# A change to a kernel

A Trainium2 kernel in raw Bass. Each change is traced through the code before it is run; then its result is given, and at the end why.

## The inputs

From the reference program:

~~~python
D_MODEL = 1024
BATCH = 1
SEQ = 256
DEPTH = 1
CHUNK = 64
Q_BLOCK = 128
EPS = 1e-6
DIFF_HEADS = 8
DIFF_DH = 64
DIFF_W = DIFF_HEADS * 2 * DIFF_DH
CH_HEADS = 8
CH_DH = 64
CH_W = CH_HEADS * CH_DH
CH_LEFT = 8
REL_CLIP = 128
PEER_HEADS = 8
PEER_NKEYS = 128
PEER_NEXP = PEER_NKEYS * PEER_NKEYS
PEER_DKEY = 128
PEER_TOPK = 16
PEER_BLOCK = 128
IN_SIZES = (DIFF_W, DIFF_W, DIFF_W, CH_W, CH_W, CH_W, D_MODEL, D_MODEL)
IN_COLS = sum(IN_SIZES)
IN_SPLITS = tuple(int(s) for s in np.cumsum(IN_SIZES)[:-1])
D_MIX = D_MODEL
D_LRU = D_MIX // 2
LRU_BLOCKS = 8
LRU_BLOCK = D_LRU // LRU_BLOCKS
CONV_WIDTH = 4
LRU_C = 8.0
N_HEADS = 8
N_KV_HEADS = 2
GQA_GROUP = N_HEADS // N_KV_HEADS
HEAD_DIM = (D_MIX - D_LRU) // N_HEADS
D_ATTN = N_HEADS * HEAD_DIM
WINDOW = 128
BLOCK_Q = 128
D_FF = 2816
RMS_EPS = 1e-6
D_IN = 2 * D_LRU + (N_HEADS + 2 * N_KV_HEADS) * HEAD_DIM
MASK_VALUE = -1e30
_drawn_inputs = setup_inputs
def setup_inputs(seed=0):
    out = dict(first_inputs(seed))
    for name, value in second_inputs(seed + 1).items():
        if name != "x":
            out[name + "_2"] = value
    return out
def setup_inputs(seed=0):
    import zlib
    import numpy as np
    out = dict(_drawn_inputs(seed))
    spreads = {}
    factors = {'b_gate': 8.0,
     'diff_lk1': 2.829,
     'diff_lq2': 2.92,
     'diff_subln_w': 4.194,
     'chunk_rel_bias': 5.658,
     'norm2_w': 8.0,
     'peer_wq': 2.976,
     'peer_keys': 2.977,
     'peer_u': 3.327,
     'peer_v': 2.956,
     'conv_b_2': 3.366,
     'b_rg_2': 42.749,
     'b_ig_2': 22.072,
     'sinks_2': 2.871,
     'ffn2_post_g_2': 3.737}
    for name, (base, spread) in spreads.items():
        noise = np.random.default_rng([zlib.crc32(name.encode()), seed]).standard_normal(out[name].shape)
        drawn = base * np.exp(spread * noise) if base else spread * noise
        out[name] = __import__('jax').numpy.asarray(drawn.astype(out[name].dtype))
    for name, factor in factors.items():
        out[name] = (out[name] * factor).astype(out[name].dtype)
    return out
~~~

## The kernel

This version passes the check below. Parts that the changes do not touch are left out, as marked.

~~~python
import numpy as np
import concourse.bass as bass
import concourse.mybir as mybir
from contextlib import ExitStack
F32 = mybir.dt.float32
F32R = mybir.dt.float32r
BF16 = mybir.dt.bfloat16
I32 = mybir.dt.int32
U32 = mybir.dt.uint32
ALU = mybir.AluOpType
ACT = mybir.ActivationFunctionType
AX = mybir.AxisListType
P = 128
T = 256
TT = T // P
D = 1024
KD = D // P
EPS = 1e-6
HEADS = 8
SUB = 64
# ... lines 21 to 23 left out
LT = 4
CONV = 4
MASKED = -1e30
LAM_INIT = 0.8 - 0.6
CW = 2048
RAW = 2
RING = 4
# ... lines 31 to 34 left out
CH = {}
NCH = 0
for _name, _n in _sizes:
    CH[_name] = NCH
# ... lines 39 to 42 left out
UN = {}
_n0 = 0
for _name, _n in _usizes:
    UN[_name] = _n0
# ... lines 47 to 49 left out
QW = NKEY // QG
# ... lines 51 to 54 left out
def build_program(nc, A, out):
    ctx = ExitStack()
    with ctx:
        def sem(name):
            return ctx.enter_context(nc.semaphore(name))
        def sb(name, shape, dt=F32, at=ctx):
            return at.enter_context(nc.sbuf_tensor(name, shape, dt))
        raw = sb("raw", [P, RAW, CW])
        wh = sb("wh", [P, RING, CW], F32R)
        wl = sb("wl", [P, RING, CW], F32R)
        resid = sb("resid", [P, TT, D])
        xh = sb("xh", [P, KD, T], F32R)
        xl = sb("xl", [P, KD, T], F32R)
# ... lines 68 to 87 left out
        junk = sb("junk", [P, D], at=st)
        st1 = ExitStack()
        gate = sb("gate", [P, 16, T], at=st1)
        oc = sb("oc", [P, TT, 4, P], at=st1)
# ... lines 92 to 94 left out
        subw = sb("subw", [P, P], at=st1)
        bgate = sb("bgate", [P, 16], at=st1)
        sso = sb("sso", [P, 16], at=st1)
        so = [sb(f"so{k}", [P, 16], I32 if k == 0 else F32, at=st1) for k in range(5)]
        s_sb = sb("s_sb", [P, 2, 2, T], at=st1)
        p_sb = sb("p_sb", [P, 2, 2, T], at=st1)
        pT = sb("pT", [P, 2, 4, P], at=st1)
# ... lines 102 to 163 left out
        gr = sb("gr", [P, LT, T], at=st1)
# ... lines 165 to 168 left out
        bd = sb("bd", [P, 2, LT, P], at=st1)
        cols = sb("cols", [P, 9, LT], at=st1)
        lsg = sb("lsg", [P, 6, LT], at=st1)
        ones = sb("ones", [P, P], at=st1)
# ... lines 173 to 175 left out
        wv = sb("wv", [P, T], at=st1)
# ... lines 177 to 191 left out
        acc = ctx.enter_context(nc.psum_tensor("acc", [P, 4, 512], F32))
        ub = ctx.enter_context(nc.psum_tensor("ub", [P, 2, 512], F32))
        mb = ctx.enter_context(nc.psum_tensor("mb", [P, 2, 512], F32))
        raw_in = [sem(f"raw_in{k}") for k in range(RAW)]
        w_high = sem("w_high")
        w_low = sem("w_low")
        c_done = sem("c_done")
        u_free = sem("u_free")
        c_read = sem("c_read")
        t_in = sem("t_in")
# ... lines 202 to 220 left out
        dve = sem("dve")
        at_sc = sem("at_sc")
        at_b = sem("at_b")
        at_sk = sem("at_sk")
        nd_ok = sem("nd_ok")
        nh_ok = sem("nh_ok")
        at_ex = sem("at_ex")
        at_a = sem("at_a")
        at_t = sem("at_t")
# ... lines 230 to 235 stand in the diff
        sk_ps = sem("sk_ps")
        sk_sb = sem("sk_sb")
        tk_x = sem("tk_x")
        tk_e = sem("tk_e")
        ix_in = sem("ix_in")
        ix_ps = sem("ix_ps")
        ix_sb = sem("ix_sb")
        ix_l = sem("ix_l")
        iota_ok = sem("iota_ok")
# ... lines 245 to 280 left out
        def _(sp):
# ... lines 282 to 285 left out
            def load(c, slot):
                sp.wait_ge(w_low, c - RAW + 1)
                sp.dma_start(raw[:, slot, :],
                             stream[bass.ds(c, 1)].rearrange("a p n -> p (a n)")).then_inc(raw_in[slot], 16)
# ... lines 290 to 300 left out
        def _(pool):
# ... lines 302 to 319 left out
            pool.dma_start(subw[:, :], A["subln"].to_broadcast([P, P])).then_inc(par1, 16)
            pool.dma_start(bgate[:, :], A["b_gate"]).then_inc(par1, 16)
# ... lines 322 to 342 left out
            def load(n, k):
                pool.wait_ge(a_l, n - 3)
                pool.sem_inc(pool_go, 1)
                pool.dma_start(hid[:, k, :, :].rearrange("p a b -> p (a b)"),
                               hidden[bass.ds(n, 1)].rearrange("a p n -> p (a n)")).then_inc(fetch[k], 16)
# ... lines 348 to 387 left out
            pool.memset(ones[:, :], 1.0).then_inc(x2_sb, 1)
            pool.memset(bd[:, :, :, :], 0.0).then_inc(pool_c, 1)
# ... lines 390 to 406 left out
        def _(act):
            def split(c, slot):
                act.wait_ge(raw_in[slot % RAW], arrived(c, slot))
                if not isinstance(c, int) or c >= RING:
                    act.wait_ge(c_done, c - RING + 1)
                act.copy(wh[:, slot, :], raw[:, slot % RAW, :]).then_inc(w_high, 1)
# ... lines 413 to 415 left out
            def ahead(c):
                if isinstance(c, int) and c + AHEAD < NCH:
                    split(c + AHEAD, (c + AHEAD) % RING)
            def ahead_at(c, cmod):
                split(c + AHEAD, (cmod + AHEAD) % RING)
# ... lines 421 to 427 left out
            def read_acc(dst, stage, banks=4):
                act.wait_ge(c_done, CH[stage] + dict(_sizes)[stage])
                for b in range(banks):
                    tt, nb = (b // 2, b % 2) if banks == 4 else (b, 0)
                    last = act.copy(dst[:, tt, nb * 512:nb * 512 + 512], acc[:, b, :])
# ... lines 433 to 435 left out
            def squares(src_of, scratch, ready=True, nh=None):
                for tt in range(TT):
# ... lines 438 to 440 left out
                    if not ready and tt == 1 and nh is not None:
# ... lines 442 to 450 left out
            def acc_of(tt):
                return acc[:, 2 * tt:2 * tt + 2, :].rearrange("p a b -> p (a b)")
            def scaled(dst):
                nrs[0] += 1
                act.wait_ge(rs_ok, nrs[0])
                act.activation(dst[:, 1, :], dst[:, 1, :], ACT.Copy, scale=rstd[:, 1:2]).then_inc(t_in, 1)
            act.wait_ge(x_in, 16)
            squares(resid_of, junk, ready=False)
# ... lines 459 to 461 left out
            transposed(xh, xl, KD)
            split(AHEAD - 1, AHEAD - 1)
            for j in range(4):
                ahead(j)
                act.wait_ge(c_done, j + 1)
                act.copy(qkT[:, 2 * j:2 * j + 2, :],
                         ub[:, j % 2, :].rearrange("p (a b) -> p a b", a=2)).then_inc(u_free, 1)
            with act.Fori(1, 3) as i:
                for j in range(4):
                    ahead_at(i * 4 + j, j)
                    act.wait_ge(c_done, i * 4 + (j + 1))
                    act.copy(qkT[:, bass.ds(i * 8 + 2 * j, 2), :],
                             ub[:, j % 2, :].rearrange("p (a b) -> p a b", a=2)).then_inc(u_free, 1)
            for c in range(CH["vd"], CH["vd"] + 4):
                ahead(c)
            read_acc(vd, "vd")
            for c in range(CH["vc"], CH["vc"] + 2):
# ... lines 479 to 493 stand in the diff
                def exps(n):
                    b = n % 2
                    nk = P * (1 + b)
                    act.wait_ge(at_b, n0 + n + 1)
                    for r in range(2):
                        act.activation(pb_[:, b, r, 0:nk], sb_[:, b, r, 0:nk], ACT.Exp,
                                       bias=mx_[:, b, r:r + 1], scale=-1.0,
                                       accum_out=r_[:, b, r:r + 1]).then_inc(at_ex, 1)
                    if sink:
                        for r in range(2):
                            act.activation(es2[:, b, r:r + 1], sinkb[:, n // 2, r:r + 1], ACT.Exp,
                                           bias=mx_[:, b, r:r + 1]).then_inc(at_sk, 1)
                def turn(n):
                    b = n % 2
                    act.wait_ge(at_t, n0 + n + 1)
# ... lines 509 to 522 stand in the diff
                    exps(n)
                    if n >= 2:
                        output(n - 2)
                    if n >= 1:
                        turn(n - 1)
                    if beside is not None:
                        beside(n)
# ... lines 530 to 538 stand in the diff
                ahead(c)
            squares(resid_of, junk)
            scaled(y)
            transposed(xh, xl, KD)
            for u in range(4):
                ahead(CH["wq"] + u)
                act.wait_ge(c_done, CH["wq"] + u + 1)
                act.copy(pqT[:, 2 * u:2 * u + 2, :],
                         ub[:, (UN["wq"] + u) % 2, :].rearrange("p (a b) -> p a b", a=2)).then_inc(u_free, 1)
            for n in range(4):
                tt, k = n // 2, n % 2
                act.wait_ge(sk_ps, n + 1)
                for s in range(2):
                    last = act.copy(sc12[:, tt, 4 * k:4 * k + 4, s, :],
                                    acc[:, 2 * k + s, :].rearrange("p (a b) -> p a b", a=4))
                last.then_inc(sk_sb, 1)
            CU, CV = CH["pu"], CH["pv"]
            def hidden_step(n, nmod):
                ahead_at(n + CU, CU + nmod)
                act.wait_ge(c_done, n + (CU + 1))
                if not isinstance(n, int) or n >= 4:
                    act.wait_ge(spill[nmod % 4], (n - nmod % 4) * 4)
                act.activation(hid[:, nmod % 4, :, :].rearrange("p a b -> p (a b)"), ub[:, nmod % 2, :],
                               ACT.Gelu).then_inc(hd_g, 1)
            for n in range(TOPK_U):
                hidden_step(n, n)
                for tt in range(TT):
# ... lines 566 to 568 left out
                    if n == min(16 * tt + 17, TOPK_U - 1):
                        act.wait_ge(ix_ps, tt + 1)
                        for k, dst in enumerate((i1T, i2T)):
                            act.copy(dst[:, tt * P:tt * P + P], mb[:, tt, k * P:k * P + P])
                        act.copy(gT[:, 0, tt * P:tt * P + P], mb[:, tt, 2 * P:3 * P]).then_inc(ix_sb, 1)
            def spread(n, b, tok, qb):
                act.wait_ge(g_ps, n + 1)
                act.copy(G[:, qb * QW:qb * QW + QW, tok],
                         mb[:, b, 0:GT * QW].rearrange("p (t i) -> p i t", i=QW)).then_inc(g_sb, 1)
            for q in range(2):
                with act.Fori(0, 4) as i:
                    for j in range(4):
                        hidden_step(i * 4 + (TOPK_U + 16 * q + j), j)
                        for g in range(2):
                            spread(i * 8 + (GROUPS * q + 2 * j + g), g,
                                   bass.ds(i * (8 * GT) + (2 * j + g) * GT, GT), q)
            def high_step(n, nmod):
                act.wait_ge(hd_m, n + 1)
                if not isinstance(n, int) or n >= 2:
                    act.wait_ge(c_done, n + (CV - 1))
                act.copy(ah[:, nmod % 2, :, :], hid[:, nmod % 4, :, :]).then_inc(a_h, 1)
# ... lines 590 to 608 left out
            def ffn(gu, dn, nf):
# ... lines 610 to 613 left out
                def hidden(c, cmod, u, umod, n, b):
                    ahead_at(c, cmod)
                    act.wait_ge(c_done, c + 1)
                    if not isinstance(n, int) or n >= 2:
                        act.wait_ge(f_f, n - 1)
                    act.activation(fs[:, b, :], ub[:, umod % 2, 0:T], ACT.Silu).then_inc(f_s, 1)
# ... lines 620 to 626 left out
                act.wait_ge(c_done, CH[dn] + 11)
# ... lines 628 to 633 left out
            for u in range(7):
                ahead(CH["in2"] + u)
                act.wait_ge(c_done, CH["in2"] + u + 1)
                b = (UN["in2"] + u) % 2
                src = ub[:, b, :].rearrange("p (a b) -> p a b", a=2)
                if u < 2:
                    act.copy(xin[:, 2 * u:2 * u + 2, CONV - 1:], src).then_inc(u_free, 1)
                elif u < 4:
                    act.activation(gl[:, 2 * u - 4:2 * u - 2, :], src, ACT.Gelu_apprx_tanh).then_inc(u_free, 1)
                elif u < 6:
                    act.copy(q2T[:, 2 * u - 8:2 * u - 6, :], src).then_inc(u_free, 1)
                else:
                    act.copy(q2T[:, 4, :], src[:, 0, :]).then_inc(u_free, 1)
# ... lines 647 to 652 left out
            act.copy(v2[:, :, :], mb[:, :, 0:P]).then_inc(v2_sb, 1)
# ... lines 654 to 674 left out
            act.wait_ge(c_done, CH["wo"] + 4)
# ... lines 676 to 678 left out
        def _(v):
            steps = [0]
            def link(ins):
                steps[0] += 1
                ins.then_inc(dve, 1)
                v.wait_ge(dve, steps[0])
            def low(c, slot):
                v.wait_ge(w_high, c + 1)
                v.tensor_tensor(wl[:, slot, :], raw[:, slot % RAW, :], wh[:, slot, :].bitcast(F32),
                                ALU.subtract).then_inc(w_low, 1)
            def ahead(c):
                if c + AHEAD < NCH:
                    low(c + AHEAD, (c + AHEAD) % RING)
            def ahead_at(c, cmod):
                low(c + AHEAD, (cmod + AHEAD) % RING)
            def rsqrt(dst, src, ti, ta, tb):
                link(v.tensor_scalar(ti, src.bitcast(I32), 1, None, ALU.logical_shift_right))
                link(v.tensor_scalar(dst.bitcast(I32), ti, -1.0, float(0x5F3759DF), ALU.mult, ALU.add))
                for _ in range(3):
                    link(v.tensor_tensor(ta, dst, dst, ALU.mult))
                    link(v.scalar_tensor_tensor(tb, ta, -0.5, src, ALU.mult, ALU.mult))
                    link(v.scalar_tensor_tensor(dst, tb, 1.5, dst, ALU.add, ALU.mult))
            nwb = [0]
            def rms(src, dst, scratch, factor=1.0, width=D):
                for tt in range(TT):
                    ins = v.tensor_tensor_reduce(scratch, src[:, tt, :], src[:, tt, :], 1.0, 0.0,
# ... lines 705 to 713 left out
                for tt in range(TT):
                    last = v.scalar_tensor_tensor(dst[:, tt, :], src[:, tt, :], rstd[:, tt:tt + 1],
# ... lines 716 to 721 left out
            def go_transpose():
                v.engine_nop().then_inc(t_in, 2)
            nsq = [0]
            def weighted(src_of, dst, banks=False):
# ... lines 726 to 728 left out
                if banks:
                    v.tensor_tensor(dst[:, 1, :], src_of(1), wb[:, n % 2, :], ALU.mult).then_inc(half_ok, 1)
                    v.wait_ge(sq_ok, nsq[0] + 1)
                    last = v.tensor_tensor(dst[:, 0, :], src_of(0), wb[:, n % 2, :], ALU.mult)
                else:
                    for tt in range(TT):
                        last = v.tensor_tensor(dst[:, tt, :], src_of(tt), wb[:, n % 2, :], ALU.mult)
# ... lines 736 to 738 left out
                link(v.tensor_scalar(var[:, :], ssq[:, :], 1.0 / D, EPS, ALU.mult, ALU.add))
                rsqrt(rstd[:, :], var[:, :], nw_i[:, :], nw_a[:, :], nw_b[:, :])
# ... lines 741 to 743 left out
            def acc_of(tt):
                return acc[:, 2 * tt:2 * tt + 2, :].rearrange("p a b -> p (a b)")
            def norm(dst):
                weighted(resid_of, dst)
                v.engine_nop().then_inc(rs_ok, 1)
                v.tensor_scalar(dst[:, 0, :], dst[:, 0, :], rstd[:, 0:1], None, ALU.mult).then_inc(t_in, 1)
            nr = [0]
            def next_resid(ins):
                nr[0] += 1
                ins.then_inc(r_ok, 1)
            def add_norm(stage, scratch, factor=1.0):
                v.wait_ge(c_done, CH[stage] + dict(_sizes)[stage])
# ... lines 756 to 758 left out
                for tt in range(TT):
                    next_resid(v.scalar_tensor_tensor(resid[:, tt, :], scratch[:, tt, :], rstd[:, tt:tt + 1],
                                                      resid[:, tt, :], ALU.mult, ALU.add))
                v.wait_ge(r_ok, nr[0])
            def transposed(dh, dl, tiles, to=0, bank=acc):
# ... lines 764 to 778 left out
            v.wait_ge(par1, 48)
            for k in range(2):
                link(v.tensor_tensor_reduce(lqj[:, :], lq[:, 2 * k, :], lq[:, 2 * k + 1, :], 1.0, 0.0,
                                            ALU.mult, ALU.add, lams[:, k:k + 1]))
            v.engine_nop().then_inc(lam_s, 2)
            transposed(xh, xl, KD)
            low(AHEAD - 1, AHEAD - 1)
            with v.Fori(0, 3) as i:
                for j in range(4):
# ... lines 788 to 796 stand in the diff
            v.wait_ge(rb_ok, 1)
            def biased(n, n0, dst, bias_of, mx_, start_of):
# ... lines 799 to 805 stand in the diff
            def first_bias(n):
                if n < 16:
                    v.wait_ge(nh_ok, n // 2 + 1)
                biased(n, 0, s_sb, lambda n, r: ndh[:, n // 2 % 2, :] if n < 16 else rb[:, 2 * (n // 2 - 8) + r, :],
                       smx, lambda n, r: 3.0e38)
            def first_weights(n):
                b, nk = n % 2, P * (1 + n % 2)
                v.wait_ge(at_ex, 2 * n + 2)
                if n >= 4:
                    v.wait_ge(at_d, n - 3)
                if n < 16:
                    link(v.reciprocal(rr[:, n % 4, :], rs[:, b, :]))
                    link(v.scalar_tensor_tensor(rc[:, b:b + 1], rr[:, n % 4, 1:2], rs[:, b, 0:1],
                                                lams[:, 5:6], ALU.mult, ALU.mult))
                    v.scalar_tensor_tensor(p_sb[:, b, 0, 0:nk], p_sb[:, b, 1, 0:nk], rc[:, b:b + 1],
# ... lines 821 to 851 stand in the diff
                v.wait_ge(c_done, CH["bd"] + u + 1)
                v.tensor_tensor(mg[:, 2 * u:2 * u + 2, :], ub[:, n % 2, :].rearrange("p (a b) -> p a b", a=2),
                                gate[:, 2 * u:2 * u + 2, :], ALU.mult).then_inc(u_free, 1)
            for u in range(4):
                if u % 2 == 0:
                    ahead(CH["bc"] + u // 2)
                n = UN["bc"] + u
                v.wait_ge(c_done, CH["bc"] + u // 2 + 1)
                gslice = gate[:, 8 + 2 * u:10 + 2 * u, :]
                v.tensor_tensor(gslice, ub[:, n % 2, :].rearrange("p (a b) -> p a b", a=2),
                                gslice, ALU.mult).then_inc(u_free, 1)
                v.wait_ge(u_free, 2 + n + 1)
                m = mg[:, 2 * u:2 * u + 2, :]
                link(v.tensor_tensor(m, m, gslice, ALU.add))
                link(v.tensor_copy(xh[:, 2 * u:2 * u + 2, :], m))
                v.tensor_tensor(xl[:, 2 * u:2 * u + 2, :], m, xh[:, 2 * u:2 * u + 2, :].bitcast(F32),
# ... lines 868 to 870 left out
            for c in range(CH["out"], CH["out"] + 4):
                ahead(c)
            def add_acc(stage):
                v.wait_ge(c_done, CH[stage] + dict(_sizes)[stage])
                for tt in range(TT):
                    next_resid(v.tensor_tensor(resid[:, tt, :], resid[:, tt, :], acc_of(tt), ALU.add))
# ... lines 877 to 879 left out
            transposed(xh, xl, KD)
            for u in range(4):
                ahead(CH["wq"] + u)
# ... lines 883 to 885 left out
            def beside():
                if nu[0] < TOPK_U:
                    ahead(CU + nu[0])
                    nu[0] += 1
            def rest_of_gate(tt):
                v.wait_ge(ix_sb, tt + 1)
                rest, tok = gTr[:, tt * P:tt * P + P], slice(tt * P, tt * P + P)
                link(v.tensor_tensor(rest, mb[:, tt, 2 * P:3 * P], gT[:, 0, tok], ALU.subtract))
# ... lines 894 to 896 left out
            for tt in range(TT):
                v.wait_ge(sk_sb, 2 * tt + 2)
                units = [(h, s) for h in range(PEER_H) for s in range(2)]
                def each(items, ops):
                    for k, it in enumerate(items):
                        ins = ops(*it)
# ... lines 903 to 1002 left out
            def ffn(gu, dn, nf):
# ... lines 1004 to 1006 left out
                def hidden(c, cmod, umod, n, b, dst):
# ... lines 1008 to 1014 left out
                    v.tensor_copy(fh[:, dst, :], ff[:, b:b + 1, :]).then_inc(u_free, 1)
                    v.wait_ge(u_free, 2 + U - nf + n + 1)
# ... lines 1017 to 1031 left out
            def softplus(part):
# ... lines 1033 to 1037 left out
                elif part == 1:
                    v.wait_ge(ls_e, 1)
                    v.tensor_scalar(lsg[:, 2, :], lsg[:, 1, :], 1.0, None, ALU.add).then_inc(ls_z, 1)
# ... lines 1041 to 1053 left out
            def convolve(t):
                v.wait_ge(u_free, 2 + UN["in2"] + 2)
                link(v.tensor_scalar(xc[:, t, :], xin[:, t, 0:T], cols[:, 0, t:t + 1], cols[:, 4, t:t + 1],
                                     ALU.mult, ALU.add))
                for w in range(1, CONV):
                    ins = v.scalar_tensor_tensor(xc[:, t, :], xin[:, t, w:w + T], cols[:, w, t:t + 1],
# ... lines 1060 to 1062 left out
                ins.then_inc(xc_ok, 1)
            for u in range(7):
                ahead(CH["in2"] + u)
# ... lines 1066 to 1076 left out
            def win_weights(n):
# ... lines 1078 to 1080 left out
                if n >= 4:
                    v.wait_ge(at_d, 24 + n - 3)
                link(v.tensor_tensor(rs2[:, b, :], rs2[:, b, :], es2[:, b, :], ALU.add))
# ... lines 1084 to 1087 left out
            for t in range(LT):
                v.wait_ge(rg_sb, t + 1)
                ins = v.tensor_scalar(la[:, t, :], gr[:, t, :], lsg[:, 3, t:t + 1], None, ALU.mult)
            ins.then_inc(la_ok, 1)
            def lru_beside(n):
                if n == 0:
                    v.wait_ge(xc_ok, LT)
                    link(v.tensor_tensor(gi[:, :, :], gi[:, :, :], xc[:, :, :], ALU.mult))
                elif n == 1:
                    v.wait_ge(la_e, 2)
                    link(v.tensor_tensor(gr[:, :, :], la[:, :, :], la[:, :, :], ALU.mult))
                    v.scalar_tensor_tensor(th[:, :, :], gr[:, :, :], 1.0, th[:, :, :], ALU.add, ALU.mult
                                           ).then_inc(m2_ok, 1)
                elif n == 4:
                    v.wait_ge(mu_ok, 1)
                    link(v.tensor_tensor(gi[:, :, :], gi[:, :, :], th[:, :, :], ALU.mult))
                    for t in range(2):
                        ins = v.tensor_tensor_scan(hs[:, t, :], la[:, t, :], gi[:, t, :], 0.0, ALU.mult, ALU.add)
                elif n == 5:
                    for t in range(2, 4):
                        ins = v.tensor_tensor_scan(hs[:, t, :], la[:, t, :], gi[:, t, :], 0.0, ALU.mult, ALU.add)
                    link(ins)
                    v.wait_ge(u_free, 2 + UN["in2"] + 4)
                    link(v.tensor_tensor(hs[:, :, :], hs[:, :, :], gl[:, :, :], ALU.mult))
                elif n == 6:
                    v.tensor_tensor(gr[:, :, :], hs[:, :, :], hs[:, :, :], ALU.mult).then_inc(yq_ok, 1)
            for n in range(8):
                if n + 1 < 8:
                    win_bias(n + 1)
# ... lines 1117 to 1123 stand in the diff
                                             ALU.mult, ALU.mult)
            link(ins)
            link(v.tensor_copy(xh[:, 0:LT, :], hs[:, :, :]))
            v.tensor_tensor(xl[:, 0:LT, :], hs[:, :, :], xh[:, 0:LT, :].bitcast(F32), ALU.subtract
                            ).then_inc(yl_ok, 1)
            v.wait_ge(at_d, 32)
            o2f = o2[:, :, :, :].rearrange("p a b c -> p a (b c)")
            rms(o2f, o2f, y_again[:, 0, 0:512], width=512)
            go_transpose()
            ahead(CH["wo"])
            transposed(xh, xl, 4, to=4, bank=ub)
            for c in range(CH["wo"] + 1, CH["wo"] + 4):
                ahead(c)
# ... lines 1137 to 1139 left out
        def _(pe):
            pe.sem_inc(u_free, 2)
# ... lines 1142 to 1144 left out
            def transpose(src, tiles, bank=acc):
                nin[0] += 2
                pe.wait_ge(t_in, nin[0])
                if nt[0]:
                    pe.wait_ge(t_low, nt[0])
                for g in range(tiles // 2):
                    for k in range(2):
                        for tt in range(TT):
                            col = (2 * g + k) * P
                            last = pe.transpose(bank[:, g, k * T + tt * P:k * T + tt * P + P],
                                                src[:, tt, col:col + P], ident[:, :])
                    last.then_inc(t_ps, 1)
                    nt[0] += 1
            def three(dst, stand, move, first, last):
                (sh, sl), (mh, ml) = stand, move
# ... lines 1160 to 1174 stand in the diff
                unit(cmod % RING, u, umod % 2, tiles=tiles).then_inc(c_done, 1)
            def acc_chunk(c, cmod, sh, sl, k0, first, last, width=2):
                pe.wait_ge(w_low, c + 1)
                slot = cmod % RING
                for k in range(4 // width):
                    for tt in range(TT):
                        for nb in range(width):
                            o = (k * width + nb) * 512
                            tok = slice(tt * P, tt * P + P)
                            ins = three(acc[:, tt * width + nb, :],
                                        (sh[:, k0 + k, tok], sl[:, k0 + k, tok]),
                                        (wh[:, slot, o:o + 512], wl[:, slot, o:o + 512]),
                                        first and k == 0, last and k == 4 // width - 1)
                ins.then_inc(c_done, 1)
            transpose(y, KD)
            pe.wait_ge(t_low, nt[0])
            with pe.Fori(0, 3) as i:
                for j in range(4):
                    unit_chunk(i * 4 + j, j, i * 4 + j, j)
            for k in range(4):
                acc_chunk(CH["vd"] + k, CH["vd"] + k, xh, xl, 2 * k, k == 0, k == 3)
# ... lines 1196 to 1206 stand in the diff
                    if n >= 2:
# ... lines 1208 to 1214 stand in the diff
                    b = n % 2
                    pe.wait_ge(at_a, n0 + n + 1)
# ... lines 1217 to 1223 stand in the diff
                def output(n):
                    b = n % 2
                    pe.wait_ge(at_v, n0 + n + 1)
                    if n >= 2:
                        pe.wait_ge(at_d, n0 + n - 1)
                    parts = 1 if single_of(n) else 2
# ... lines 1230 to 1236 stand in the diff
                if first is not None:
                    first()
                for n in range(count):
                    if n + 1 < count:
# ... lines 1241 to 1256 stand in the diff
            for u in range(4):
                pe.wait_ge(w_low, CH["bd"] + u + 1)
                n = UN["bd"] + u
                unit((CH["bd"] + u) % RING, n, n % 2, sh=odh, sl=odl).then_inc(c_done, 1)
            for c in range(CH["bc"], CH["bc"] + 2):
                pe.wait_ge(w_low, c + 1)
                for k in range(2):
                    n = UN["bc"] + 2 * (c - CH["bc"]) + k
                    last = unit(c % RING, n, n % 2, kt=4, at=k * 2 * 4 * P, sh=och, sl=ocl)
                last.then_inc(c_done, 1)
            pe.wait_ge(bt_done, 4)
            for k in range(4):
                acc_chunk(CH["out"] + k, CH["out"] + k, xh, xl, 2 * k, k == 0, k == 3)
            transpose(y, KD)
            pe.wait_ge(t_low, nt[0])
            for u in range(4):
                unit_chunk(CH["wq"] + u, CH["wq"] + u, UN["wq"] + u, UN["wq"] + u)
            pe.wait_ge(u_free, 2 + UN["wq"] + 4)
            pe.wait_ge(keys_in, 16)
            for n in range(4):
# ... lines 1277 to 1279 left out
                for s in range(2):
                    rows = slice(SUB * s, SUB * s + SUB)
                    for h in range(4):
                        last = pe.matmul(acc[:, 2 * k + s, h * NKEY:(h + 1) * NKEY],
                                         pqT[rows, 4 * k + h, tt * P:tt * P + P],
                                         keysT[rows, 4 * k + h, :], start=True, stop=True)
                last.then_inc(sk_ps, 1)
            CU, CV = CH["pu"], CH["pv"]
            def hidden_step(n, nmod):
                if not isinstance(n, int) or n >= 2:
                    pe.wait_ge(hd_g, n - 1)
                unit_chunk(n + CU, CU + nmod, None, nmod)
            def turn_indices(tt):
                pe.wait_ge(ix_in, tt + 1)
                srcs = (esel[:, 0, :], esel[:, 1, :], gate_t[:, :, :].rearrange("p h k -> p (h k)"))
                for k, src in enumerate(srcs):
                    last = pe.transpose(mb[:, tt, k * P:k * P + P], src, ident[:, :])
                last.then_inc(ix_ps, 1)
            def spread(n, b):
# ... lines 1299 to 1301 left out
                for k in range(GT):
                    dst = mb[:, b, k * QW:k * QW + QW]
                    for part in range(3):
                        last = pe.matmul(dst, one1[:, b, :, k], g2[:, b, part, :, k],
# ... lines 1306 to 1331 left out
            for q in range(QG):
                if q == 0:
                    for j in range(4):
                        value_step(0, 0, j, first=j == 0)
                with pe.Fori(1 if q == 0 else 0, 3) as i:
# ... lines 1337 to 1340 left out
            def ffn(gu, dn, nf):
                transpose(y_again, KD)
                pe.wait_ge(t_low, nt[0])
                C, U = CH[gu], UN[gu]
                for j in range(2):
                    unit_chunk(C + j, C + j, U + j, U + j)
                with pe.Fori(0, 5) as i:
                    for j in range(2, 6):
                        unit_chunk(i * 4 + (C + j), C + j, i * 4 + (U + j), U + j)
# ... lines 1350 to 1353 left out
            transpose(y_again, KD)
            pe.wait_ge(t_low, nt[0])
            for u in range(6):
                unit_chunk(CH["in2"] + u, CH["in2"] + u, UN["in2"] + u, UN["in2"] + u)
            c = CH["in2"] + 6
            pe.wait_ge(w_low, c + 1)
            unit(c % RING, UN["in2"] + 6, (UN["in2"] + 6) % 2, tiles=1)
            for tt in range(TT):
                for k in range(KD):
                    o = (KD + k) * P
                    tok = slice(tt * P, tt * P + P)
                    last = three(mb[:, tt, 0:P], (xh[:, k, tok], xl[:, k, tok]),
                                 (wh[:, c % RING, o:o + P], wl[:, c % RING, o:o + P]), k == 0, k == KD - 1)
            last.then_inc(c_done, 1)
            def lru_gates():
                pe.wait_ge(par2, 96)
                pe.wait_ge(v2_sb, 1)
                for t in range(LT):
                    pe.wait_ge(xc_ok, t + 1)
                    dst = (ub, mb)[t // 2][:, t % 2, :]
                    pe.matmul(dst[:, 0:T], bd[:, 0, t, :], xc[:, t, :], start=True, stop=True)
                    pe.matmul(dst[:, T:2 * T], bd[:, 1, t, :], xc[:, t, :], start=True, stop=True
                              ).then_inc(rg_ps, 1)
                pe.wait_ge(rg_sb, LT)
            pe.wait_ge(u_free, 2 + UN["in2"] + 7)
            attention(8, 24, lambda n: q2T[:, n // 2, :], lambda n: q2T[:, 4, :], p2_sb, p2T,
                      lambda n, kb, r, w: v2[:, kb, r * SUB:r * SUB + SUB], lambda n: False, first=lru_gates)
# ... lines 1381 to 1389 stand in the diff
            pe.wait_ge(t_low, nt[0])
            for k in range(2, 4):
                acc_chunk(CH["wo"] + k, CH["wo"] + k, xh, xl, 2 * k, False, k == 3)
            ffn("gu2", "dn2", FT)
def layout(inputs):
    n = {k: np.asarray(a) for k, a in inputs.items()}
    def tiles(w):
        k, m = w.shape
        return w.reshape(k // P, P, m // P, P).transpose(2, 1, 0, 3)
    def chunks(t):
        per = CW // (t.shape[2] * P)
# ... lines 1401 to 1403 left out
        per = CW // m
# ... lines 1405 to 1408 left out
    parts = {
        "qk": chunks(tiles(np.concatenate([qd, kd, qc, kc], axis=1))),
        "vd": wide(vd), "vc": wide(vc), "gate": chunks(tiles(gates)),
        "bd": chunks(tiles(n["w_branch_diff"][0])), "bc": chunks(tiles(n["w_branch_chunk"][0])),
        "out": wide(n["w_out"][0]), "wq": chunks(tiles(n["peer_wq"][0])),
    }
    u = n["peer_u"][0].reshape(NKEY, NKEY, KD, P).transpose(1, 3, 2, 0)
# ... lines 1416 to 1463 left out
~~~

## The check

Each version is built for the chip and then run in the instruction-level simulator with its race detector on. The run must end, and the outputs must be finite and agree with the reference within bounds. A version can fail by a data race, a semaphore race, a deadlock, NaN or inf, wrong values, a read of memory that it has not written, or a refusal by the build. The simulator fills memory that was never written with NaN and refuses most reads of bytes that still belong to an earlier tile.

## Change 1, to the kernel above

~~~diff
--- before.py
+++ after.py
@@ -230,6 +230,7 @@
         at_v = sem("at_v")
         at_o = sem("at_o")
         at_d = sem("at_d")
+        gate_ok = sem("gate_ok")
         lam_s = sem("lam_s")
         lam_e = sem("lam_e")
         bt_done = sem("bt_done")
@@ -479,15 +480,6 @@
                 ahead(c)
             read_acc(vc, "vc", banks=2)
             act.wait_ge(par1, 48)
-            with act.Fori(0, 2) as i:
-                for j in range(4):
-                    ahead_at(i * 4 + (CH["gate"] + j), CH["gate"] + j)
-                    act.wait_ge(c_done, i * 4 + (CH["gate"] + j + 1))
-                    for k in range(2):
-                        last = act.activation(gate[:, bass.ds(i * 8 + (2 * j + k), 1), :],
-                                              ub[:, j % 2, k * T:k * T + T].rearrange("p (a b) -> p a b", a=1),
-                                              ACT.Sigmoid, bias=bgate[:, bass.ds(i * 8 + (2 * j + k), 1)])
-                    last.then_inc(u_free, 1)
             act.wait_ge(lam_s, 2)
             act.activation(lams[:, 2:4], lams[:, 0:2], ACT.Exp).then_inc(lam_e, 1)
             def attention(count, n0, sb_, pb_, pt_, mx_, r_, rr_, blocks_of, out_of, sink=False, beside=None):
@@ -509,14 +501,14 @@
                     if n >= 2:
                         act.wait_ge(at_o, n0 + n - 1)
                     w = blocks_of(n)
-                    act.copy(pt_[:, b, 0:w, :], ub[:, b, 0:w * P].rearrange("p (a b) -> p a b", a=w)
+                    act.copy(pt_[:, b, 0:w, :], mb[:, b, 0:w * P].rearrange("p (a b) -> p a b", a=w)
                              ).then_inc(at_v, 1)
                 def output(n):
                     act.wait_ge(at_o, n0 + n + 1)
                     parts, dst = out_of(n)
                     w = P // parts
                     for r in range(parts):
-                        last = act.activation(dst[:, r * w:r * w + w], mb[:, n % 2, r * w:r * w + w],
+                        last = act.activation(dst[:, r * w:r * w + w], acc[:, 2 + n % 2, r * w:r * w + w],
                                               ACT.Copy, scale=rr_[:, n % 4, r:r + 1])
                     last.then_inc(at_d, 1)
                 for n in range(count):
@@ -530,9 +522,20 @@
                 output(count - 2)
                 turn(count - 1)
                 output(count - 1)
+            def gates_beside(n):
+                if n % 3 == 2:
+                    g = n // 3
+                    ahead(CH["gate"] + g)
+                    act.wait_ge(c_done, CH["gate"] + g + 1)
+                    for k in range(2):
+                        last = act.activation(gate[:, 2 * g + k, :], ub[:, (UN["gate"] + g) % 2, k * T:k * T + T],
+                                              ACT.Identity, bias=bgate[:, 2 * g + k:2 * g + k + 1])
+                    last.then_inc(u_free, 1)
             attention(24, 0, s_sb, p_sb, pT, smx, rs, rr, lambda n: (1 if n < 16 else 2) * (1 + n % 2),
                       lambda n: (1, y[:, n % 2, n // 2 * P:n // 2 * P + P]) if n < 16 else
-                      (2, oc[:, n % 2, (n - 16) // 2, :]))
+                      (2, oc[:, n % 2, (n - 16) // 2, :]), beside=gates_beside)
+            act.wait_ge(u_free, 2 + UN["bd"])
+            act.activation(gate[:, :, :], gate[:, :, :], ACT.Sigmoid).then_inc(gate_ok, 1)
             transposed(odh, odl, KD)
             transposed(och, ocl, 4)
             for c in range(CH["bd"], CH["bd"] + 6 + 4):
@@ -788,9 +791,6 @@
                     ahead_at(i * 4 + j, j)
             for c in range(CH["vd"], CH["gate"]):
                 ahead(c)
-            with v.Fori(0, 2) as i:
-                for j in range(4):
-                    ahead_at(i * 4 + (CH["gate"] + j), CH["gate"] + j)
             v.wait_ge(lam_e, 1)
             link(v.tensor_tensor(lams[:, 4:5], lams[:, 3:4], lams[:, 2:3], ALU.subtract))
             link(v.tensor_scalar(lams[:, 5:6], lams[:, 4:5], -LAM_INIT, None, ALU.add))
@@ -799,7 +799,7 @@
                 b, nk = n % 2, P * (1 + n % 2)
                 v.wait_ge(at_sc, n0 + n + 1)
                 for r in range(2):
-                    last = v.tensor_tensor_reduce(dst[:, b, r, 0:nk], acc[:, 2 * b + r, 0:nk],
+                    last = v.tensor_tensor_reduce(dst[:, b, r, 0:nk], acc[:, b, r * T:r * T + nk],
                                                   bias_of(n, r)[:, T - nk:T], -0.125, start_of(n, r),
                                                   ALU.add, ALU.min, mx_[:, b, r:r + 1])
                 last.then_inc(at_b, 1)
@@ -821,31 +821,42 @@
                                            p_sb[:, b, 0, 0:nk], ALU.mult, ALU.add).then_inc(at_a, 1)
                 else:
                     v.reciprocal(rr[:, n % 4, :], rs[:, b, :]).then_inc(at_a, 1)
+            def heads_norm(n):
+                if n in (18, 19):
+                    tt = n - 18
+                    if tt == 0:
+                        v.wait_ge(at_d, 16)
+                    for h in range(HEADS):
+                        o = y[:, tt, h * P:h * P + P]
+                        ins = v.tensor_tensor_reduce(junk[:, h * P:h * P + P], o, o, 1.0, 0.0, ALU.mult, ALU.add,
+                                                     sso[:, tt * 8 + h:tt * 8 + h + 1])
+                    link(ins)
+                elif n == 20:
+                    link(v.tensor_scalar(so[1][:, :], sso[:, :], 1.0 / P, EPS, ALU.mult, ALU.add))
+                    rsqrt(so[2][:, :], so[1][:, :], so[0][:, :], so[3][:, :], so[4][:, :])
+                    link(v.tensor_scalar(so[2][:, :], so[2][:, :], 1.0 - LAM_INIT, None, ALU.mult))
+                elif n in (21, 22):
+                    tt = n - 21
+                    for h in range(HEADS):
+                        o = y[:, tt, h * P:h * P + P]
+                        ins = v.scalar_tensor_tensor(o, o, so[2][:, tt * 8 + h:tt * 8 + h + 1], subw[:, :],
+                                                     ALU.mult, ALU.mult)
+                    ins.then_inc(t_in, 1)
             first_bias(0)
             for n in range(24):
                 if n + 1 < 24:
                     first_bias(n + 1)
                 first_weights(n)
+                if n % 3 == 2:
+                    ahead(CH["gate"] + n // 3)
+                heads_norm(n)
             v.wait_ge(at_d, 24)
-            for tt in range(TT):
-                for h in range(HEADS):
-                    o = y[:, tt, h * P:h * P + P]
-                    link(v.tensor_tensor_reduce(junk[:, 0:P], o, o, 1.0, 0.0, ALU.mult, ALU.add,
-                                                sso[:, tt * 8 + h:tt * 8 + h + 1]))
-            link(v.tensor_scalar(so[1][:, :], sso[:, :], 1.0 / P, EPS, ALU.mult, ALU.add))
-            rsqrt(so[2][:, :], so[1][:, :], so[0][:, :], so[3][:, :], so[4][:, :])
-            link(v.tensor_scalar(so[2][:, :], so[2][:, :], 1.0 - LAM_INIT, None, ALU.mult))
-            for tt in range(TT):
-                for h in range(HEADS):
-                    o = y[:, tt, h * P:h * P + P]
-                    link(v.scalar_tensor_tensor(o, o, so[2][:, tt * 8 + h:tt * 8 + h + 1], subw[:, :],
-                                                ALU.mult, ALU.mult))
-            go_transpose()
             go_transpose()
             transposed(odh, odl, KD)
             transposed(och, ocl, 4)
             mg = y[:, :, :].rearrange("p a (b c) -> p (a b) c", c=T)
             v.wait_ge(t_low, 4 + 4 + 2)
+            v.wait_ge(gate_ok, 1)
             for u in range(4):
                 ahead(CH["bd"] + u)
                 n = UN["bd"] + u
@@ -1117,7 +1128,7 @@
                 win_weights(n)
                 lru_beside(n)
             v.wait_ge(ss_ps, 1)
-            link(v.tensor_scalar(wv[:, :], acc[:, 3, 0:T], 1.0 / 512, EPS, ALU.mult, ALU.add))
+            link(v.tensor_scalar(wv[:, :], acc[:, 1, 0:T], 1.0 / 512, EPS, ALU.mult, ALU.add))
             rsqrt(wr_[:, :], wv[:, :], wi_[:, :], wa_[:, :], wb_[:, :])
             for t in range(LT):
                 ins = v.scalar_tensor_tensor(hs[:, t, :], hs[:, t, :], cols[:, 8, t:t + 1], wr_[:, :],
@@ -1160,15 +1171,18 @@
                 pe.matmul(dst, sh, mh, start=first, stop=False)
                 pe.matmul(dst, sh, ml, start=False, stop=False)
                 return pe.matmul(dst, sl, mh, start=False, stop=last)
+            def unit_tile(slot, ubank, t, kt=KD, at=0, sh=xh, sl=xl):
+                for k in range(kt):
+                    o = at + (t * kt + k) * P
+                    last = three(ub[:, ubank, t * T:t * T + T],
+                                 (wh[:, slot, o:o + P], wl[:, slot, o:o + P]),
+                                 (sh[:, k, :], sl[:, k, :]), k == 0, k == kt - 1)
+                return last
             def unit(slot, u, ubank, kt=KD, at=0, sh=xh, sl=xl, tiles=2):
                 if u is not None:
                     pe.wait_ge(u_free, u + 1)
                 for t in range(tiles):
-                    for k in range(kt):
-                        o = at + (t * kt + k) * P
-                        last = three(ub[:, ubank, t * T:t * T + T],
-                                     (wh[:, slot, o:o + P], wl[:, slot, o:o + P]),
-                                     (sh[:, k, :], sl[:, k, :]), k == 0, k == kt - 1)
+                    last = unit_tile(slot, ubank, t, kt, at, sh, sl)
                 return last
             def unit_chunk(c, cmod, u, umod, tiles=2):
                 pe.wait_ge(w_low, c + 1)
@@ -1196,11 +1210,7 @@
             pe.wait_ge(c_read, 1)
             for k in range(2):
                 acc_chunk(CH["vc"] + k, CH["vc"] + k, xh, xl, 4 * k, k == 0, k == 1, width=1)
-            with pe.Fori(0, 2) as i:
-                for j in range(4):
-                    unit_chunk(i * 4 + (CH["gate"] + j), CH["gate"] + j,
-                               i * 4 + (UN["gate"] + j), UN["gate"] + j)
-            def attention(count, n0, q_of, k_of, pb_, pt_, v_of, single_of, first=None):
+            def attention(count, n0, q_of, k_of, pb_, pt_, v_of, single_of, first=None, beside=None):
                 def scores(n):
                     b = n % 2
                     nk = P * (1 + b)
@@ -1208,7 +1218,7 @@
                         pe.wait_ge(at_b, n0 + n - 1)
                     for r in range(2):
                         rows = slice(SUB * r, SUB * r + SUB)
-                        last = pe.matmul(acc[:, 2 * b + r, 0:nk], q_of(n)[rows, b * P:b * P + P],
+                        last = pe.matmul(acc[:, b, r * T:r * T + nk], q_of(n)[rows, b * P:b * P + P],
                                          k_of(n)[rows, 0:nk], start=True, stop=True)
                     last.then_inc(at_sc, 1)
                 def turn(n):
@@ -1217,7 +1227,7 @@
                     at = 0
                     for r in range(1 if single_of(n) else 2):
                         for kb in range(1 + b):
-                            last = pe.transpose(ub[:, b, at:at + P], pb_[:, b, r, kb * P:kb * P + P],
+                            last = pe.transpose(mb[:, b, at:at + P], pb_[:, b, r, kb * P:kb * P + P],
                                                 ident[:, :])
                             at += P
                     last.then_inc(at_t, 1)
@@ -1230,7 +1240,7 @@
                     w = P // parts
                     for r in range(parts):
                         for kb in range(1 + b):
-                            last = pe.matmul(mb[:, b, r * w:r * w + w], pt_[:, b, r * (1 + b) + kb, :],
+                            last = pe.matmul(acc[:, 2 + b, r * w:r * w + w], pt_[:, b, r * (1 + b) + kb, :],
                                              v_of(n, kb, r, w), start=kb == 0, stop=kb == b)
                     last.then_inc(at_o, 1)
                 scores(0)
@@ -1241,16 +1251,28 @@
                         scores(n + 1)
                     if n >= 1:
                         output(n - 1)
+                    if beside is not None:
+                        beside(n)
                     turn(n)
                 output(count - 1)
             pe.wait_ge(c_read, 2)
-            pe.wait_ge(u_free, 2 + UN["bd"])
             def v1(n, kb, r, w):
                 j = (n % 16) // 2
                 return (vd if n < 16 else vc)[:, kb, j * P + r * w:j * P + r * w + w]
+            def gates_beside(n):
+                g, t = n // 3, n % 3
+                if t < 2:
+                    c, u = CH["gate"] + g, UN["gate"] + g
+                    if t == 0:
+                        pe.wait_ge(w_low, c + 1)
+                        pe.wait_ge(u_free, u + 1)
+                    last = unit_tile(c % RING, u % 2, t)
+                    if t == 1:
+                        last.then_inc(c_done, 1)
             attention(24, 0, lambda n: qkT[:, n // 2 if n < 16 else 16 + (n - 16) // 2, :],
                       lambda n: qkT[:, 8 + n // 2 if n < 16 else 20 + (n - 16) // 2, :],
-                      p_sb, pT, v1, lambda n: n < 16)
+                      p_sb, pT, v1, lambda n: n < 16, beside=gates_beside)
+            pe.wait_ge(at_d, 24)
             transpose(y, KD)
             transpose(oc[:, :, :, :].rearrange("p a b c -> p a (b c)"), 4)
             pe.wait_ge(t_low, nt[0])
@@ -1381,9 +1403,10 @@
             pe.wait_ge(at_b, 32)
             pe.wait_ge(yq_ok, 1)
             for t in range(LT):
-                last = pe.matmul(acc[:, 3, 0:T], ones[:, :], gr[:, t, :], start=t == 0, stop=t == LT - 1)
+                last = pe.matmul(acc[:, 1, 0:T], ones[:, :], gr[:, t, :], start=t == 0, stop=t == LT - 1)
             last.then_inc(ss_ps, 1)
             pe.wait_ge(yl_ok, 1)
+            pe.wait_ge(at_d, 32)
             for k in range(2):
                 acc_chunk(CH["wo"] + k, CH["wo"] + k, xh, xl, 2 * k, k == 0, False)
             transpose(o2[:, :, :, :].rearrange("p a b c -> p a (b c)"), 4, bank=ub)
~~~

### Trace

1. The hunks, in order.
- New semaphore `gate_ok`.
- ACT: the gate `Fori` (waits on `c_done`, increments `u_free`) is removed.
- ACT `turn` reads `mb[:, b]` instead of `ub`; `output` reads `acc[:, 2 + n % 2]` instead of `mb`.
- ACT `gates_beside`: Identity plus bias from `ub` into `gate`, then one Sigmoid over `gate` that increments `gate_ok`.
- DVE: the gate `ahead_at` loop is removed; `biased` reads `acc[:, b, r*T:r*T+nk]`.
- DVE: `heads_norm` moves into the loop; one `go_transpose` becomes two `t_in` increments; a wait on `gate_ok` is added.
- DVE: `wv` reads `acc[:, 1]`.
- PE: `unit_tile` is split out; the gate `Fori` and `pe.wait_ge(u_free, 2 + UN["bd"])` are removed.
- PE: `scores` writes `acc[:, b, r*T:...]`, `turn` writes `mb[:, b]`, `output` writes `acc[:, 2+b]`.
- PE: `gates_beside`, waits `at_d >= 24` and `at_d >= 32`; the sum of squares goes to `acc[:, 1]`.

2. PE `scores`. `acc` is `[P, 4, 512]` fp32, so each index of dim 1 is one 2 KiB bank. For n=0: b=0, nk=128. The r=0 matmul has `rows` 0:64 and writes bank 0, columns 0:128. The r=1 matmul has `rows` 64:128 and writes bank 0, columns 256:384. Both outputs cover 128 partitions. For n=1: bank 1, columns 0:256 and 256:512, in range. Before the change `acc[:, 2 * b + r]` gave r=0 and r=1 separate banks.

3. Do these two matmuls share a row tile? The Trainium skill, "TensorE: Matmul & The Clock Gate", states that the row position of a tile follows the start partition of its operands, and that matmuls in distinct row groups run concurrently, starting a few ns apart. K=64 at partition 0 and K=64 at partition 64 are two different row tiles. Matmuls start and end in program order, but the second starts while the first still writes.

4. Is anything between them? The loop `for r in range(2)` holds only the `pe.matmul`; `last.then_inc(at_sc, 1)` comes after both, and `pe.wait_ge(at_b, n0 + n - 1)` comes before both. The Trainium skill, "PSUM — Partial Sum Buffer", states that different row tiles cannot access one bank at the same time, that software must synchronize them, and that such writes raise the collision error at four or more columns. Here 128 columns go to the same bank on all four quadrants. This is an unordered same-bank pair at `scores(0)`, the first instruction pair of the first attention, and it recurs on all 24 + 8 trips.

5. Written-bits in that bank. The second `start=True` clears the bank's bits but keeps the data, and both groups are single matmuls, so no sum is lost by the flags. DVE reads after `at_sc >= n+1`; PE rewrites bank b after `at_b >= n-1`. Against the earlier contents, `pe.wait_ge(c_read, 2)` precedes `scores(0)`.

6. `mb` for the transposes. PE `turn(n)` writes `mb[:, b]`; the previous reader is ACT `turn(n-2)`, which raises `at_v` to n-1. PE `output(n-1)` precedes `turn(n)` and waits `at_v >= n`, which covers it. For n=0 and 1 no earlier reader of `mb` appears in the printed lines. In the second attention `lru_gates` writes `mb` and ends on `rg_sb >= LT` before `turn(0)`; the reader behind `rg_sb` is left out.

7. `acc` banks 2 and 3 for outputs. PE `output(n)` waits `at_d >= n0 + n - 1` for n >= 2, and ACT reads after `at_o >= n+1`. With parts=2 and b=1 the r=0 group finishes before the r=1 `start`, both with K=128. After the loop, `transpose(y, KD)` writes all four banks behind the new `at_d >= 24`; the `wo` chunks sit behind `at_d >= 32`. The move to `acc[:, 1]` is guarded by `at_b >= 32` on PE and `ss_ps` on DVE, and `yl_ok` follows the `link` of the `wv` read.

8. Gate chunks. `CH["vd"]` = 12, vc takes 16 and 17, so `CH["gate"]` = 18 and `UN["gate"]` = 12, `UN["bd"]` = 20. PE handles g at n=3g (t=0) and 3g+1 (t=1); ACT reads it at n=3g+2. For g=0: PE waits `w_low >= 19`, `u_free >= 13`; `u_free` is 14 after the qk copies. For g=2: PE at n=6 needs `u_free >= 15`, given by ACT at n=2. For g=7: PE at n=21 needs 20, given at ACT n=17. The value of `AHEAD` is left out; the printed `split(AHEAD - 1, AHEAD - 1)` and `RING = 4` bound it.

9. Deadlock? PE at n=3(g+1) needs `w_low >= 20+g`. With AHEAD=1 that is DVE's `ahead` at n=3g+2, after ACT's `ahead` at the same n, whose wait `c_done >= c - 3` is already met. ACT's `c_done >= 19+g` at n=3g+2 comes from PE at n=3g+1. DVE's `ahead` precedes `first_weights(3g+3)`, and PE `turn(3g+2)` needs only `first_weights(3g+2)`, issued earlier. No cycle forms. Between t=0 and t=1 only `mb` and `acc` are written, so the `ub` bank is left alone.

10. Sigmoid. `act.wait_ge(u_free, 22)` is met only by ACT's eighth gate increment, since the bd increments need `gate_ok`. That orders the in-place read after the Identity writes. DVE reads `gate` after `gate_ok >= 1`. Sigmoid of (x + bias) equals the old value.

11. `heads_norm`. At n=18 `at_d >= 16` covers ACT outputs 0..15, which fill `y`; ACT `output(15)` is issued at its n=17 and does not depend on DVE n=18. The eight reduces write disjoint `junk` slices, and `link` separates tt=0 from tt=1. `sso` is read at n=20 after both links. At n=21 and 22 the scalings touch disjoint slices with `so[2]` linked.

12. `t_in`. Two increments of 1 replace one `go_transpose` of 2, so PE's `nin` count matches. Both come from DVE, each on the last writer of its half; the first seven writers precede it in the strict FIFO queue. The remaining `go_transpose` follows `at_d >= 24`, for `oc`.

13. Weighing. The semaphore counts, the deadlock check and the cross-engine bank guards close on printed lines. One fault stands: step 4, two TensorE writes from different row tiles into one bank with no wait between them, present on every schedule and met at `scores(0)`. The forecast is a PSUM bank conflict there.

Verdict before the run: it fails with a data race (chance of passing: 22 in 100).

### Result

The version failed with a data race.

~~~text
PsumBankConflict: PSUM bank conflict (core 0): PE WRITE(acc) and the earlier PE WRITE(acc) both use PSUM bank 0, partitions 0-31, and nothing orders them: the earlier instruction is PE instruction #737 and engine PE is only synchronized with PE instructions through #736. PSUM collision: two Tensor Engine matmuls from different row tiles (stationary operands at SBUF partitions 0 and 64, tiling mode 64x128) write the same PSUM bank quadrant (partitions 0-127 and 0-127) without ordering. The PE array runs different row tiles of one tiling mode concurrently; on trn2 this is NRT error 1004 (PSUM_COLLISION) at 4 or more fp32 columns per matmul and silently wrong sums at 1-2 columns.
Prior Instruction I-5853 :  PE Matmult wait:S[c_read]>=2 out=[dt.float32@acc_set:[[2048, 128], [1, 128]]] in=[dt.float32@qkT_set+2048:[[6144, 64], [1, 128]], dt.float32@qkT_set:[[6144, 64], [1, 128]]] start_tensor_calc=True stop_tensor_calc=True tile_size=(64, 128) tile_position=(0, 0) 
Current Instruction I-5854 :  PE Matmult out=[dt.float32@acc_set+256:[[2048, 128], [1, 128]]] in=[dt.float32@qkT_set+395264:[[6144, 64], [1, 128]], dt.float32@qkT_set+393216:[[6144, 64], [1, 128]]] start_tensor_calc=True stop_tensor_calc=True tile_size=(64, 128) tile_position=(64, 0)  update:S[at_sc]++1
~~~

## Trying a fix

Step 4 found this fault. PE instruction #737 is the `r = 0` matmul (I-5853, position (0, 0)) and I-5854 the `r = 1` one (position (64, 0)); `acc[:, b, r * T:r * T + nk]` puts both in bank 0, and synchronization reaches only #736.

~~~diff
--- before.py
+++ after.py
@@ -232,4 +232,5 @@
         at_d = sem("at_d")
         gate_ok = sem("gate_ok")
+        at_row = sem("at_row")
         lam_s = sem("lam_s")
         lam_e = sem("lam_e")
@@ -1221,4 +1222,7 @@
                         last = pe.matmul(acc[:, b, r * T:r * T + nk], q_of(n)[rows, b * P:b * P + P],
                                          k_of(n)[rows, 0:nk], start=True, stop=True)
+                        if r == 0:
+                            last.then_inc(at_row, 1)
+                            pe.wait_ge(at_row, n0 + n + 1)
                     last.then_inc(at_sc, 1)
                 def turn(n):
~~~

`at_row` rises on completion of the `r = 0` matmul, so the `r = 1` matmul cannot start while that write is in flight. The count `n0 + n + 1` fits 24 trips and then 8 from `n0 = 24`, and no other engine is involved, so no cycle arises. Later writes to bank `b` stay behind `at_b`. What remains is a second fault hidden by this early stop, in the gate chunks or the left-out lines. Chance of passing: 83 in 100.

The patched version passed the check.

The pass confirms that the completion wait on `at_row` removes the conflict, and the run met no second fault; the patched version was not run on a chip. The patch cures the fault. Scores stay in banks 0 and 1, so the gate chunks keep `ub`. It gives up the overlap of the two row tiles in each `scores` trip. The peer score matmuls need no such wait: `acc[:, 2 * k + s, ...]` gives each row tile its own bank.

## Why change 1 failed

Different row tiles of one tiling mode may not write the same quadrant of one PSUM bank at the same time, and software must keep them apart. The message says so, and so does the Trainium skill, "PSUM — Partial Sum Buffer". The fault is real on a chip: with 128 columns per matmul the outcome is error 1004. Before the change the two matmuls also stood back to back, but `acc[:, 2 * b + r, 0:nk]` gave each `r` its own bank.

The trace in hindsight. Steps 2 to 4 decided it, and they hold. Steps 5 and 6 rested partly on left-out lines: the increments of `c_read`, the reader behind `rg_sb`. Step 13 was therefore wrong to say that the counts, the deadlock check and the bank guards close on printed lines. Step 8's `CH["vd"]` = 12 and `UN["bd"]` = 20 are inferred from loops, as `_sizes` and `_usizes` are left out; step 9 tested AHEAD=1 alone. The failing version stopped at `scores(0)`, so steps 6 to 12 were first run in the patched version, where no further fault showed. The trace named no second fault.

To carry over. When a change packs matmul outputs into fewer PSUM banks, check the start partition of each matmul's operands: two matmuls from different row tiles of one tiling mode that write the same partition quadrants need separate banks, or a wait or an explicit drain between them, even on disjoint columns.
